# A change to a kernel

A Trainium2 kernel in raw Bass. Each change is traced through the code before it is run; then its result is given, and at the end why.

## The inputs

From the reference program:

~~~python
D_MODEL = 1024
BATCH = 1
SEQ = 256
DEPTH = 1
D_MIX = D_MODEL
ATTN_HEADS = 8
HEAD_DIM = 64
D_ATTN = ATTN_HEADS * HEAD_DIM
CONV_GROUPS = 8
D_CONV = D_MIX - D_ATTN
CONV_WIDTH = 3
IDX_HEADS = 8
IDX_DIM = 64
MAX_TOPK = 256
Q_BLOCK = 128
PEER_HEADS = 8
PEER_KEYS = 128
PEER_EXPERTS = PEER_KEYS * PEER_KEYS
PEER_HALF = 128
PEER_QDIM = 2 * PEER_HALF
PEER_TOPK = 16
EPS = 1e-6
SPLITS = [D_ATTN, D_ATTN, D_ATTN, D_CONV, D_CONV, D_CONV, IDX_HEADS * IDX_DIM, IDX_DIM, IDX_HEADS]
D_IN = sum(SPLITS)
DEPTH_2 = 2
N_Q_HEADS = 8
N_KV_HEADS = 2
ATTN_WIDTH = N_Q_HEADS * HEAD_DIM
KV_WIDTH = N_KV_HEADS * HEAD_DIM
WINDOW = 128
ATTN_BLOCK = 128
GMLP_GROUPS = 4
GMLP_GROUP_DIM = 128
GMLP_WIDTH = GMLP_GROUPS * GMLP_GROUP_DIM
CHUNK = 128
SPLITS_2 = (ATTN_WIDTH, KV_WIDTH, KV_WIDTH, ATTN_WIDTH,
          GMLP_WIDTH, GMLP_WIDTH, GMLP_WIDTH, D_MODEL, D_MODEL)
IN_WIDTH = sum(SPLITS_2)
ALPHA = (2 * DEPTH_2) ** 0.25
BETA = (8 * DEPTH_2) ** -0.25
LN_EPS = 1e-5
def setup_inputs(seed=0):
    out = dict(first_inputs(seed))
    for name, value in second_inputs(seed + 1).items():
        if name != "x":
            out[name + "_2"] = value
    return out
def setup_inputs(seed=0):
    import zlib
    import numpy as np
    out = dict(_drawn_inputs(seed))
    spreads = {}
    factors = {'norm2_w': 3.552,
     'q_norm_w': 8.0,
     'k_norm_w': 8.0,
     'conv_b': 8.0,
     'attn_out_norm_w': 4.049,
     'conv_out_norm_w': 4.512,
     'b_in_2': 8.0,
     'attn_sinks_2': 58.396,
     'gmlp_ln_g_2': 64.0,
     'gmlp_ln_b_2': 64.0,
     'b_spatial_2': 29.177,
     'b_out_2': 3.041}
    for name, (base, spread) in spreads.items():
        noise = np.random.default_rng([zlib.crc32(name.encode()), seed]).standard_normal(out[name].shape)
        drawn = base * np.exp(spread * noise) if base else spread * noise
        out[name] = __import__('jax').numpy.asarray(drawn.astype(out[name].dtype))
    for name, factor in factors.items():
        out[name] = (out[name] * factor).astype(out[name].dtype)
    return out
~~~

## The kernel

This version passes the check below. Parts that the changes do not touch are left out, as marked.

~~~python
from collections import namedtuple
from contextlib import ExitStack
import concourse.bass as bass
from concourse import mybir
ALU = mybir.AluOpType
ACT = mybir.ActivationFunctionType
AX = mybir.AxisListType.X
F32 = mybir.dt.float32
F32R = mybir.dt.float32r
I32 = mybir.dt.int32
U32 = mybir.dt.uint32
P = 128
T = 256
NT = T // P
D = 1024
KC = D // P
HEADS, DH = 8, 64
HC = HEADS * DH // P
TOPK = 64
IDX_SCALE = (64 ** -0.5) * (8 ** -0.5)
ATT_SCALE = DH ** -0.5
EXPERT_HEADS, KEYS, PICKS = 8, 128, 16
LAYERS = 2
ALPHA = (2 * LAYERS) ** 0.25
RMS_EPS, LN_EPS = 1e-6, 1e-5
LOW = -3.0e38
MASKED = -1.0e30
RING = 4
PRING = 4
WUNIT = KC * 256
WPIECE = KC * P
ADA_RING = 5
ADA_TILES = 6 * D // P
ROWS = 8
N1W, N2W, B_ADA, CONV_W, CONV_B, ATT_W, CNV_W, Q_W, K_W, COLS = 0, 8, 16, 64, 76, 80, 84, 88, 89, 90
BQ, BK, BUG, BZG, BZA, BGA, BGG, BOUT, LNG, LNB, LCOLS = 0, 4, 5, 9, 13, 17, 25, 33, 41, 49, 57
RV, RVG, RSP, LROWS = 0, 128, 640, 1152
def halves(name, n=512, chunks=KC, width=256):
    return [(name, at, min(width, n - at), chunks) for at in range(0, n, width)]
UNITS_1 = halves("iq") + [("idx", 0, 136, KC)]
for name in ("q", "k", "v", "cc", "cx", "cb"):
    UNITS_1 += halves(name)
UNITS_1 += halves("out", D)
MIX_UNITS = len(UNITS_1)
for h in range(0, EXPERT_HEADS, 2):
    UNITS_1 += [("sub", h * 2 * KEYS, 4 * KEYS, 1), ("wq", h * 256, 256, KC), ("wq", h * 256 + 256, 256, KC)]
UNITS_2 = halves("q") + [("k", 0, P, KC), ("v", 0, P, KC)] + halves("vg") + halves("ug") + halves("zg") + halves("za") + \
    halves("ga", D) + halves("gg", D) + halves("ba", D, HC) + halves("bg", D, HC) + halves("out", D)
N1, N2 = len(UNITS_1), len(UNITS_2)
Piece = namedtuple("Piece", "unit column chunks place")
def pieces(units):
    out, place = [], 0
    for n, (name, at, width, chunks) in enumerate(units):
        for j in range(width // P):
            out.append(Piece(n, j * P, chunks, place))
            place += 1
        place += name == "idx"
    return out, -(-place // PRING) * PRING
ADA_AFTER = {3: range(16, 21), 6: (21, 22), 7: (23, 24), 8: (25, 26), 9: (27, 28), 18: range(29, 45), 22: range(45, 48)}
PIECES_1, SPAN_1 = pieces(UNITS_1[:MIX_UNITS])
PIECES_2, SPAN_2 = pieces(UNITS_2)
LO_1 = "p" * 21 + "d" * 16
HI_2 = "p" * 4 + "a" * 10 + "pa" * 4 + "a" * 40
LO_2 = "d" * 38 + "p" * 20 + "d" * 4
assert len(LO_1) == len(PIECES_1) and len(LO_2) == len(PIECES_2)
def starts(units):
    at = [0]
    for _, _, width, chunks in units:
        at.append(at[-1] + width * chunks)
    return at
AT_1, AT_2 = starts(UNITS_1), starts(UNITS_2)
EARLY_HEADS = (4, 6, 8)
ROUTE_STEPS = 24
LAYER_STEPS = 32
assert N2 % RING == 0
def head1(h):
    return 2 * (h % 4) + h // 4
class Chain:
    def __init__(self, eng, sem, spare=None):
        self.eng, self.sem, self.base, self.n, self.spare = eng, sem, 0, 0, spare
    def mark(self, ins):
        self.n += 1
        ins.then_inc(self.sem, 1)
    def wait(self, back=0):
        self.eng.wait_ge(self.sem, self.base + self.n - back)
        if self.spare is not None:
            self.eng.sem_inc(self.spare)
    def link(self, ins):
        self.mark(ins)
        self.wait()
    def enter(self, i, per):
        self.start = self.base + self.n
        self.base, self.n, self.per = i * per + self.start, 0, per
    def leave(self, trips):
        assert self.n == self.per, (self.n, self.per)
        self.base, self.n, self.spare = self.start + trips * self.per, 0, None
def build(nc, a, out):
    ctx = ExitStack()
    with ctx:
        def sb(name, shape, dt=F32):
            return ctx.enter_context(nc.sbuf_tensor(name, shape, dt))
        def sem(name):
            return ctx.enter_context(nc.semaphore(name))
        wring = sb("wring", [P, RING, WUNIT])
# ... lines 105 to 134 left out
        flat = rows[:, :, :].rearrange("p r d -> p (r d)")
        class Area:
            def __init__(self, ap, at=0):
                self.ap, self.at = ap, at
            def take(self, n):
                self.at += n
                assert self.at <= self.ap.shape[1]
                return self.ap[:, self.at - n:self.at]
        r1 = Area(flat)
        ada = r1.take(ADA_RING * D).rearrange("p (s d) -> p s d", s=ADA_RING)
        cbc = r1.take(D)
        sq = r1.take(KC * T).rearrange("p (c t) -> p c t", t=T)
        p_buf = [r1.take(HEADS * P), r1.take(HEADS * T)]
        pt_buf = [r1.take(HEADS * P), r1.take(HEADS * T)]
        cc = r1.take(HC * T).rearrange("p (c t) -> p c t", t=T)
        ytok = r1.take(NT * 512).rearrange("p (n f) -> p n f", n=NT)
        w1 = Area(work[:, :])
        iqT = w1.take(HC * T).rearrange("p (c t) -> p c t", t=T)
        ikT = w1.take(T)
        iw = w1.take(NT * HEADS).rearrange("p (n h) -> p n h", n=NT)
        qn = w1.take(HC * T).rearrange("p (c t) -> p c t", t=T)
        kn = w1.take(HC * T).rearrange("p (c t) -> p c t", t=T)
        v1 = w1.take(NT * 512).rearrange("p (n f) -> p n f", n=NT)
# ... lines 158 to 205 left out
        brow = r4.take(LAYERS * LROWS)[0:1].rearrange("o (l n) -> o l n", l=LAYERS)
# ... lines 207 to 215 left out
        def full(ap):
            return ap.bitcast(F32)
        pj = ctx.enter_context(nc.psum_tensor("pj", [P, 2, 512], F32))
        aux = ctx.enter_context(nc.psum_tensor("aux", [P, 6, 512], F32))
        h2_tok = [pj[:, :, :].rearrange("p b n -> p (b n)"), aux[:, 0:2, :].rearrange("p b n -> p (b n)")]
        x_loaded, c_loaded, cols_loaded, par_loaded = sem("x_loaded"), sem("c_loaded"), sem("cols_loaded"), sem("par_loaded")
        w_loaded = [sem(f"w_loaded{s}") for s in range(RING)]
        ada_loaded = [sem(f"ada_loaded{s}") for s in range(ADA_RING)]
        ada_used = sem("ada_used")
        pool_chain, dve_chain, act_chain = sem("pool_chain"), sem("dve_chain"), sem("act_chain")
        pool_spare, dve_spare = sem("pool_spare"), sem("dve_spare")
        const_ready = sem("const_ready")
        c_silu = sem("c_silu")
        squares = sem("squares")
        sums = sem("sums")
        std_ready = sem("std_ready")
        h_ready = sem("h_ready")
# ... lines 233 to 236 left out
        h_split, mix_hi, mix_split = sem("h_split"), sem("mix_hi"), sem("mix_split")
# ... lines 238 to 245 left out
        def at(l, per, k):
            return k if l is None else l * per + k
# ... lines 248 to 251 left out
        queries, queries_out = sem("queries"), sem("queries_out")
        expert_scores, scores_out = sem("expert_scores"), sem("scores_out")
        late_loaded = sem("late_loaded")
# ... lines 255 to 258 left out
        v_loaded = [sem(f"v_loaded{s}") for s in range(ROWS)]
        u_used, v_used = sem("u_used"), sem("v_used")
# ... lines 261 to 274 left out
        def seats(banks):
            out, m = [], 0
            for b, n in enumerate(banks):
                out += [(b, j, m, m + n) for j in range(n)]
                m += n
            return out
        SEATS_1, SEATS_2 = seats(BANKS_1), seats(BANKS_2)
        assert len(SEATS_1) == M1 and len(SEATS_2) == M2
        def chunk_out(m, l=None, width=T):
            b, j, _, _ = (SEATS_1 if l is None else SEATS_2)[m]
            return pj[:, b % 2, j * T:j * T + width]
        def chunk_wait(eng, m, l=None):
            if l is None:
                eng.wait_ge(proj, SEATS_1[m][3])
            else:
                eng.wait_ge(proj, l * M2 + (M1 + SEATS_2[m][3]))
        def done(units, token_major):
            n, out = 0, []
            for name, at, width, _ in units:
                for j in range(width // P):
                    if name not in token_major:
                        n += 1
                        out.append(n)
                    else:
                        n += NT if at and j == 0 else 0
                        out.append(n if at else n + 1)
                n += name == "idx"
            return out
# ... lines 303 to 307 left out
        def bank_free(pe, m, l=None):
            own, at_ = (OWN_1, SEATS_1) if l is None else (OWN_2, SEATS_2)
            b, j, first, _ = at_[m]
            if j == 0 and b >= 2:
                last = at_[first - 1][2]
                who = own[last - 1]
                n = own[:last].count(who)
                taken_ = {"a": taken_act, "d": taken_dve}[who]
                if l is None:
                    pe.wait_ge(taken_, n)
                else:
                    pe.wait_ge(taken_, l * {"a": A2, "d": D2}[who] + {"a": A1, "d": D1}[who] + n)
        def w_wait(eng, n, l=None):
            if l is None:
                eng.wait_ge(w_loaded[n % RING], 16 * (n // RING + 1))
            else:
                eng.wait_ge(w_loaded[(N1 + n) % RING], l * (16 * N2 // RING) + 16 * ((N1 + n) // RING + 1))
        def w_slot(n, l=None):
            _, _, width, chunks = (UNITS_1 if l is None else UNITS_2)[n]
            s = n % RING if l is None else (N1 + n) % RING
            return wring[:, s, 0:chunks * width].rearrange("p (k n) -> p k n", n=width)
        def parts(n, l=None):
            piece = (PIECES_1 if l is None else PIECES_2)[n]
            return [z[:, piece.place % PRING, 0:piece.chunks * P].rearrange("p (k n) -> p k n", n=P) for z in (whi, wlo)]
        def part_pairs(n):
            def at_(k, l):
                s = (PIECES_1 if l is None else PIECES_2)[n].place % PRING
                return [z[:, s:s + 2, k * P:(k + 1) * P] for z in (whi, wlo)]
            return at_
        def piece_of_unit(n, l=None):
            piece = (PIECES_1 if l is None else PIECES_2)[n]
            return w_slot(piece.unit, l)[:, :, piece.column:piece.column + P]
        def split_hi(eng, n, l=None):
            plan, span = (PIECES_1, 0) if l is None else (PIECES_2, SPAN_2)
            if plan[n].column == 0 or (l is not None and HI_2[n - 1] != HI_2[n]):
                w_wait(eng, plan[n].unit, l)
            before = [k for k, z in enumerate(plan) if z.place <= plan[n].place - PRING]
            if before:
                if l is None:
                    eng.wait_ge(proj, DONE_1[before[-1]])
                else:
                    eng.wait_ge(proj, l * M2 + (M1 + DONE_2[before[-1]]))
            elif l is not None:
                last = [k for k, z in enumerate(plan) if z.place <= plan[n].place - PRING + span][-1]
                eng.wait_ge(proj, l * M2 + (M1 + DONE_2[last] - M2))
            if l is None or HI_2[n] == "a":
                nc.scalar.copy(parts(n, l)[0], piece_of_unit(n, l)).then_inc(w_hi["a"], 1)
            else:
                eng.sem_inc(pool_spare)
                eng.tensor_copy(parts(n, l)[0], piece_of_unit(n, l)).then_inc(w_hi["p"], 1)
        def split_lo(eng, who, n, l=None):
            assert (LO_1 if l is None else LO_2)[n] == who
            if l is None:
                eng.wait_ge(w_hi["a"], n + 1)
            else:
                by = HI_2[n]
                eng.wait_ge(w_hi[by], l * HI_2.count(by) + ((len(LO_1) if by == "a" else 0) + HI_2[:n + 1].count(by)))
            hi, lo = parts(n, l)
            eng.tensor_tensor(lo, piece_of_unit(n, l), full(hi), ALU.subtract).then_inc(w_lo[who], 1)
        def split_wait(eng, n, l=None):
            if l is None:
                eng.wait_ge(w_lo[LO_1[n]], LO_1[:n + 1].count(LO_1[n]))
            else:
                who = LO_2[n]
                eng.wait_ge(w_lo[who], l * LO_2.count(who) + (LO_1.count(who) + LO_2[:n + 1].count(who)))
        def last_piece(u, plan):
            return max(n for n, z in enumerate(plan) if z.unit == u)
        def q1(h, t):
            return qn[64 * (h // 4):64 * (h // 4) + 64, h % 4, t * P:(t + 1) * P]
        def k1(h, s):
            return kn[64 * (h // 4):64 * (h // 4) + 64, h % 4, 0:s]
        def q2(h, t):
            return qT[64 * (h // 4):64 * (h // 4) + 64, h % 4, t * P:(t + 1) * P]
        def k2(h, s):
            return kT[64 * (h // 4):64 * (h // 4) + 64, 0:s]
        def probs(buf, t, h):
            s = (t + 1) * P
            return buf[t][:, h * s:(h + 1) * s]
        def probs_T(buf, t, s):
            return buf[t][:, s * HEADS * P:(s + 1) * HEADS * P].rearrange("p (h q) -> p h q", q=P)
        def logit_bank(t, h):
            return aux[:, h // 4, (h % 4) * P:(h % 4 + 1) * P] if t == 0 else \
                aux[:, 2 + h // 2, (h % 2) * T:(h % 2 + 1) * T]
        block = ctx.enter_context(nc.Block())
        @block.sync
        def _(sp):
            sp.dma_start(xT[:, :, :], a["xT"].rearrange("c p t -> p c t")).then_inc(x_loaded, 16)
            def load_ada(n):
                if n >= ADA_RING:
                    sp.wait_ge(ada_used, n - ADA_RING + 1)
                sp.dma_start(ada[:, n % ADA_RING, :], a["w_ada"][n]).then_inc(ada_loaded[n % ADA_RING], 16)
            for n in range(2 * KC):
                load_ada(n)
            for n, (name, at, width, chunks) in enumerate(UNITS_1):
                if n >= RING:
                    was = n - RING
                    if was < MIX_UNITS:
                        split_wait(sp, last_piece(was, PIECES_1))
                        if UNITS_1[was][0] == "idx":
                            sp.wait_ge(proj, DONE_1[last_piece(was, PIECES_1)] + 1)
                    elif UNITS_1[was][0] == "wq":
                        sp.wait_ge(queries, UNITS_1[was][1] // P + 2)
                    else:
                        sp.wait_ge(expert_scores, UNITS_1[was][1] // (2 * KEYS) + 2)
                sp.dma_start(wring[:, n % RING, 0:width * chunks], a["w1"][:, AT_1[n]:AT_1[n + 1]]).then_inc(w_loaded[n % RING], 16)
                for k in ADA_AFTER.get(n, ()):
                    load_ada(k)
            sp.wait_ge(queries, 2 * EXPERT_HEADS)
            sp.wait_ge(expert_scores, EXPERT_HEADS)
            with sp.Fori(0, LAYERS) as l:
                for n, (name, at, width, chunks) in enumerate(UNITS_2):
                    slot = (N1 + n) % RING
                    if n >= RING:
                        split_wait(sp, last_piece(n - RING, PIECES_2), l)
                    else:
                        k = last_piece(n - RING + N2, PIECES_2)
                        who = LO_2[k]
                        sp.wait_ge(w_lo[who], l * LO_2.count(who) + (LO_1.count(who) - LO_2[k + 1:].count(who)))
                    sp.dma_start(wring[:, slot, 0:width * chunks],
                                 a["w2"][bass.ds(l, 1), :, AT_2[n]:AT_2[n + 1]].rearrange("o p n -> (o p) n")).then_inc(w_loaded[slot], 16)
            sp.wait_ge(x_ready, KC * (1 + LAYERS))
            sp.dma_start(out.rearrange("c p t -> p c t"), xT[:, :, :]).then_inc(stored, 16)
            sp.wait_ge(stored, 16)
        @block.gpsimd
        def _(pool):
# ... lines 433 to 436 left out
            pool.memset(ones[:, :], 1.0).then_inc(const_ready, 1)
            pool.memset(zeros[:, 0:1], 0.0).then_inc(u_used, ROWS)
            pool.memset(zeros[:, 1:], 0.0).then_inc(v_used, ROWS)
            pool.memset(mean[:, :], 1.0 / D).then_inc(const_ready, 1)
            chain.link(pool.memset(ident[:, :], 0.0))
# ... lines 442 to 466 left out
            for t in range(NT):
                with pool.Fori(0, EXPERT_HEADS // 2) as i:
                    for par in range(2):
                        pool.wait_ge(routed, 2 * i + (t * EXPERT_HEADS + par + 1))
                        for table, dst, loaded, used in ((a["peer_u"], 0, u_loaded, u_used), (a["peer_v"], ROWS, v_loaded, v_used)):
                            for j in range(PICKS):
                                pool.wait_ge(used, i * (2 * PICKS) + ((t * EXPERT_HEADS + par) * PICKS + j + 1))
                                pool.sem_inc(spare)
                                pool.indirect_dma_start(
                                    out=rows[:, dst + j % ROWS, :], out_offset=None, in_=table,
                                    in_offset=bass.IndirectOffsetOnAxis(ap=expert[par][:, j:j + 1], axis=0)) \
                                    .then_inc(loaded[j % ROWS], 16)
            pool.wait_ge(s_taken, NT * EXPERT_HEADS)
            pool.iota(distance, pattern=[[-1, T]], base=P, channel_multiplier=1).then_inc(bias_iota, 1)
            pool.wait_ge(bias_lin, HEADS)
            chain.link(pool.affine_select(out=bias8[:, :, :], in_=bias8[:, :, :], compare_op=ALU.is_ge, fill=MASKED,
                                          base=P, pattern=[[0, HEADS], [-1, T]], channel_multiplier=1))
            pool.affine_select(out=bias8[:, :, :], in_=bias8[:, :, :], compare_op=ALU.is_ge, fill=MASKED,
                               base=-1, pattern=[[0, HEADS], [1, T]], channel_multiplier=-1).then_inc(bias_ready, 1)
            with pool.Fori(0, LAYERS) as l:
                for n in range(PRING):
                    split_hi(pool, n, l)
                pool.wait_ge(x_ready, l * KC + KC)
                pool.wait_ge(taken_dve, l * D2 + D1)
                pool.sem_inc(spare)
                for c in range(KC):
                    ins = pool.tensor_scalar(xb[:, c, :], xT[:, c, :], ALPHA, None, ALU.mult)
                    ins.then_inc(xb_ready, 1)
# ... lines 495 to 499 left out
        def _(act):
# ... lines 501 to 511 left out
            rounded = [0]
            def round_to(n, l=None):
                for k in range(rounded[0], n):
                    if l is None or HI_2[k] == "a":
                        split_hi(act, k, l)
                rounded[0] = n
# ... lines 518 to 527 left out
            taken = [0]
            def take(dst, func=ACT.Copy, l=None, width=T, sq_to=None, **kw):
                m = taken[0]
                taken[0] += 1
                chunk_wait(act, m, l)
                if sq_to is not None:
                    nc.scalar.activation(sq_to, chunk_out(m, l, width), ACT.Square).then_inc(qk_sq, 1)
                nc.scalar.activation(dst, chunk_out(m, l, width), func, **kw).then_inc(taken_act, 1)
            for c in range(4):
                take(iqT[:, c, :])
# ... lines 538 to 542 left out
            for b in range(6):
                act.wait_ge(idx_raw, b + 1)
                dst = relu[0][:, b * 512:(b + 1) * 512] if b < 2 else relu[1][:, (b - 2) * 512:(b - 1) * 512]
                nc.scalar.activation(dst, aux[:, b, :], ACT.Relu).then_inc(idx_relu, 1)
            for c in range(4):
                take(qn[:, c, :], sq_to=sq[:, c, :])
# ... lines 549 to 554 left out
            def qk_root(n):
                for b in range(2):
                    act.wait_ge(qk_sum, 2 * n + b + 1)
                    nc.scalar.activation(sq[:, 4 * n + 2 * b:4 * n + 2 * b + 2, :].rearrange("p c t -> p (c t)"),
                                         aux[:, 2 * n + b, :], ACT.Sqrt, bias=eps[:, 0:1], scale=1.0 / DH).then_inc(qk_std, 1)
# ... lines 560 to 568 left out
            def exps(s, buf, t, l=None):
                act.wait_ge(s["negmax"], at(l, NT, t + 1))
                for h in range(HEADS):
                    nc.scalar.activation(probs(buf, t, h), probs(buf, t, h), ACT.Exp, bias=smax[:, t, h:h + 1],
                                         accum_out=ssum[:, t, h:h + 1]).then_inc(s["probs"], 1)
            def p_out(s, buf, t, l=None):
                for k in range(t + 1):
                    for hh in range(2):
                        b = 2 * t + 2 * k + hh
                        act.wait_ge(s["p_turned"], at(l, 6, b + 1))
                        nc.scalar.copy(probs_T(buf, t, k)[:, 4 * hh:4 * hh + 4, :].rearrange("p h q -> p (h q)"), aux[:, b, :]) \
                            .then_inc(s["p_out"], 1)
# ... lines 581 to 622 left out
            def next_head(g):
                nc.scalar.copy(s_cur[:, :, :].rearrange("p s k -> p (s k)"),
                               s_all[:, bass.ds(g, 1), :].rearrange("p o k -> p (o k)")).then_inc(s_taken, 1)
            def scored(lo, hi):
                for h in range(lo, hi):
                    for s in range(2):
                        act.wait_ge(queries, 2 * h + s + 1)
                        if h >= 2:
                            act.wait_ge(expert_scores, h - 1)
                        nc.scalar.copy(pq[:, h % 2, s, :], aux[:, 4 + s, 0:T]).then_inc(queries_out, 1)
                    act.wait_ge(expert_scores, h + 1)
                    nc.scalar.copy(s_all[:, h::EXPERT_HEADS, :], aux[:, h % 2, :].rearrange("p (n k) -> p n k", n=NT)).then_inc(scores_out, 1)
            def gates(t, par, i, last=False):
                g = t * EXPERT_HEADS + par
                act.wait_ge(routed, 2 * i + (g + 1))
                nc.scalar.activation(gate, top, ACT.Exp, bias=negtop, accum_out=gate_sum).then_inc(gate_exp, 1)
                if not last:
                    next_head(2 * i + (g + 1))
                act.wait_ge(u_used, i * (2 * PICKS) + ((g + 1) * PICKS + ROWS))
                nc.scalar.activation(act_dots, dots, ACT.Gelu_apprx_tanh).then_inc(dots_act, 1)
            def sums_out(t):
                act.wait_ge(v_used, (t + 1) * EXPERT_HEADS * PICKS + ROWS)
                if t:
                    act.wait_ge(peer_turned, 2 * t)
                for b in range(2):
                    nc.scalar.copy(peer_tok[:, b * 512:(b + 1) * 512], aux[:, 2 + 2 * t + b, :]).then_inc(peer_out, 1)
# ... lines 649 to 651 left out
            scored(1, EARLY_HEADS[0])
            act.wait_ge(scores_out, EARLY_HEADS[0])
            gates(0, 0, 0)
            scored(EARLY_HEADS[0], EARLY_HEADS[1])
            gates(0, 1, 0)
            scored(EARLY_HEADS[1], EARLY_HEADS[2])
            act.wait_ge(scores_out, EXPERT_HEADS)
            with act.Fori(1, EXPERT_HEADS // 2) as i:
                for par in range(2):
                    gates(0, par, i)
            sums_out(0)
            with act.Fori(0, EXPERT_HEADS // 2 - 1) as i:
                for par in range(2):
                    gates(1, par, i)
            for par in range(2):
                gates(1, par, EXPERT_HEADS // 2 - 1, last=par == 1)
            act.wait_ge(s_taken, NT * EXPERT_HEADS)
            act.dma_start(lnv.rearrange("p l k f -> p (l k f)"),
                          a["lnv"].partition_broadcast(P).rearrange("p o d -> p (o d)")).then_inc(late_loaded, 16)
            sums_out(1)
            act.wait_ge(u_used, NT * EXPERT_HEADS * PICKS + ROWS)
            act.dma_start(brow.rearrange("o l n -> o (l n)"), a["brow"]).then_inc(late_loaded, 16)
            def input_hi(l):
                for c in range(KC):
                    act.wait_ge(x_ready, l * KC + (c + 1))
                    nc.scalar.copy(xh[:, c, :], xT[:, c, :]).then_inc(xh_ready, 1)
            input_hi(0)
            with act.Fori(0, LAYERS) as l:
                taken[0] = 0
                def col(n):
                    return lcol[:, bass.ds(l, 1), n:n + 1].rearrange("p o n -> p (o n)")
                rounded[0] = PRING
                for c in range(4):
                    take(qT[:, c, :], ACT.Identity, l, bias=col(BQ + c))
                    if c % 2:
                        round_to(c + 5, l)
                take(kT, ACT.Identity, l, bias=col(BK))
                round_to(9, l)
# ... lines 690 to 755 left out
                    nc.scalar.activation(xT[:, c, :], res[:, c, :], ACT.Identity, bias=col(LNB + c)).then_inc(x_ready, 1)
                input_hi(l + 1)
        @block.tensor
        def _(pe):
            mm = nc.tensor.matmul
            chunk = [0]
            tile = [0]
            def next_unit(l=None):
                n = tile[0]
                tile[0] += 1
                w_wait(pe, n, l)
                return w_slot(n, l)
            def next_unit():
                n = tile[0]
                tile[0] += 1
                w_wait(pe, n)
                return w_slot(n)
            piece = [0]
            def next_pieces(n, l=None):
                first = piece[0]
                piece[0] += n
                for k in range(first, first + n):
                    split_wait(pe, k, l)
                return first
            def by_parts(o, w, x, start=True, stop=True):
                mm(o, w[0], x[0], start=start, stop=False)
                mm(o, w[0], x[1], start=False, stop=False)
                return mm(o, w[1], x[0], start=False, stop=stop)
            def input_parts(ready, count, at=0):
                seen = set()
                def chunk_parts(k):
                    if k not in seen:
                        pe.wait_ge(ready, count(k))
                        seen.add(k)
                    return xh[:, at + k, :], xl[:, at + k, :]
                return chunk_parts
            def whole(x, n, l=None):
                for _ in range(n):
                    hi, lo = parts(next_pieces(1, l), l)
                    chunks = hi.shape[1]
                    m = chunk[0]
                    chunk[0] += 1
                    bank_free(pe, m, l)
                    for k in range(chunks):
                        ins = by_parts(chunk_out(m, l), (hi[:, k, :], lo[:, k, :]), x(k), k == 0, k == chunks - 1)
                    ins.then_inc(proj, 1)
# ... lines 802 to 828 left out
            w = w_slot(2)
            w_wait(pe, 2)
            for t in range(NT):
                for k in range(KC):
# ... lines 833 to 844 left out
            def qk_sums(n):
                pe.wait_ge(qk_sq, 4 * n + 4)
                pe.wait_ge(idx_relu, 2 + 2 * n)
                for b in range(2):
                    mm(aux[:, 2 * n + b, :], blk[:, :], sq[:, 4 * n + 2 * b:4 * n + 2 * b + 2, :].rearrange("p c t -> p (c t)"),
                       start=True, stop=True).then_inc(qk_sum, 1)
# ... lines 851 to 854 left out
            def logits(s, q, k, l=None):
                for t in range(NT):
                    for h in range(HEADS):
                        ins = mm(logit_bank(t, h), q(h, t), k(h, (t + 1) * P), start=True, stop=True)
                        if h % (4 >> t) == (4 >> t) - 1:
                            ins.then_inc(s["logits"], 1)
            def turn_p(s, buf, l=None):
                for t in range(NT):
                    pe.wait_ge(s["probs"], at(l, NT * HEADS, (t + 1) * HEADS))
                    for k in range(t + 1):
                        for h in range(HEADS):
                            b = 2 * t + 2 * k + h // 4
                            ins = nc.tensor.transpose(aux[:, b, (h % 4) * P:(h % 4 + 1) * P], probs(buf, t, h)[:, k * P:(k + 1) * P], ident[:, :])
                            if h % 4 == 3:
                                ins.then_inc(s["p_turned"], 1)
            def sum_v(s, buf, v, l=None):
                for t in range(NT):
                    pe.wait_ge(s["p_out"], at(l, 6, 2 if t == 0 else 6))
                    for h in range(HEADS):
                        for k in range(t + 1):
                            ins = mm(aux[:, t, h * DH:(h + 1) * DH], probs_T(buf, t, k)[:, h, :], v(h, k), start=(k == 0), stop=(k == t))
                    ins.then_inc(s["summed"], 1)
            def turn_y(s, y, l=None):
                for t in range(NT):
                    pe.wait_ge(s["y_ready"], at(l, NT, t + 1))
                    for c in range(HC):
                        ins = nc.tensor.transpose(aux[:, 2 + t, c * P:(c + 1) * P], y[:, t, c * P:(c + 1) * P], ident[:, :])
                    ins.then_inc(s["y_turned"], 1)
# ... lines 883 to 899 left out
            ins.then_inc(sums, 1)
            pe.wait_ge(h_ready, 2 * KC)
            def turn_h2(t):
                for c in range(KC):
                    ins = nc.tensor.transpose(h2_tok[t][:, c * P:(c + 1) * P], hT[:, c, t * P:(t + 1) * P], ident[:, :])
                ins.then_inc(h2_turned, 1)
            tile[0] = MIX_UNITS
            def score_heads(lo, hi):
                for h in range(lo, hi):
                    if h % 2 == 0:
                        sub[0] = next_unit()
                    w = next_unit()
                    for s in range(2):
                        if h:
                            pe.wait_ge(queries_out, 2 * h + s - 1)
                        for k in range(KC):
                            ins = mm(aux[:, 4 + s, 0:T], w[:, k, s * P:(s + 1) * P], hT[:, k, :], start=(k == 0), stop=(k == KC - 1))
                        ins.then_inc(queries, 1)
                    pe.wait_ge(queries_out, 2 * h + 2)
                    if h >= 2:
                        pe.wait_ge(scores_out, h - 1)
                    for t in range(NT):
                        for s in range(2):
                            ins = mm(aux[:, h % 2, (2 * t + s) * KEYS:(2 * t + s + 1) * KEYS], pq[:, h % 2, s, t * P:(t + 1) * P],
                                     sub[0][:, 0, (2 * (h % 2) + s) * KEYS:(2 * (h % 2) + s + 1) * KEYS], start=True, stop=True)
                    ins.then_inc(expert_scores, 1)
            def zero_sums(t):
                for b in range(2):
                    mm(aux[:, 2 + 2 * t + b, :], zeros[:, :], hT[:, 0:2, :].rearrange("p c t -> p (c t)"),
                       start=True, stop=False, skip_group_check=True)
            def sum_rows(t, par, i):
                g = t * EXPERT_HEADS + par
                pe.wait_ge(diag_ready, 2 * i + (g + 1))
                for j in range(PICKS):
                    pe.wait_ge(v_loaded[j % ROWS], i * 64 + 16 * (2 * g + j // ROWS + 1))
                    for b in range(2):
                        ins = mm(aux[:, 2 + 2 * t + b, :], diag[:, j, :], rows[:, ROWS + j % ROWS, b * 512:(b + 1) * 512],
                                 start=False, stop=False, skip_group_check=True)
                    ins.then_inc(v_used, 1)
            def turn_sums(t):
                for b in range(2):
                    pe.wait_ge(peer_out, 2 * t + b + 1)
                    for c in range(4):
                        ins = nc.tensor.transpose(h2_tok[t][:, (4 * b + c) * P:(4 * b + c + 1) * P],
                                                  peer_tok[:, (4 * b + c) * P:(4 * b + c + 1) * P], ident[:, :])
                    ins.then_inc(peer_turned, 1)
# ... lines 946 to 953 left out
            score_heads(EARLY_HEADS[1], EARLY_HEADS[2])
            pe.wait_ge(scores_out, EXPERT_HEADS)
            turn_h2(1)
            with pe.Fori(1, EXPERT_HEADS // 2) as i:
# ... lines 958 to 965 left out
            with pe.Fori(0, LAYERS) as l:
                chunk[0], piece[0] = 0, 0
                pe.wait_ge(const_ready, 10)
                def bias_row(n, width):
                    return brow[:, bass.ds(l, 1), n:n + width].rearrange("o l n -> o (l n)")
                x = input_parts(x_split, lambda k: l * KC + (k + 1))
                whole(x, 4, l)
                whole(x, 1, l)
                pe.wait_ge(late_loaded, 32)
                hi, lo = parts(next_pieces(1, l), l)
                m = chunk[0]
# ... lines 977 to 1017 left out
        def _(dve):
# ... lines 1019 to 1021 left out
            def ada_dots(lo, hi):
                for n in range(lo, hi):
                    dve.wait_ge(ada_loaded[n % ADA_RING], 16 * (n // ADA_RING + 1))
                    tile = ada[:, n % ADA_RING, :]
                    v.tensor_tensor_reduce(tile, tile, cbc, 1.0, 0.0, ALU.mult, ALU.add, mod[:, n:n + 1]).then_inc(ada_used, 1)
            def ada_bias(lo, hi):
                dve.wait_ge(ada_used, hi)
                chain.link(v.tensor_tensor(mod[:, lo:hi], mod[:, lo:hi], cols[:, B_ADA + lo:B_ADA + hi], ALU.add))
            def ada_tiles(lo, hi):
                ada_dots(lo, hi)
                ada_bias(lo, hi)
            def part(n):
                return mod[:, n * KC:(n + 1) * KC]
            def norm(n, weight, scale):
                chain.link(v.tensor_scalar(gain[:, :], part(scale), 1.0, None, ALU.add))
                chain.link(v.tensor_tensor(gain[:, :], gain[:, :], cols[:, weight:weight + KC], ALU.mult))
                dve.wait_ge(std_ready, n + 1)
                chain.link(v.reciprocal(rstd[:, :], rstd[:, :]))
                for c in range(KC):
                    v.scalar_tensor_tensor(hT[:, c, :], xT[:, c, :], gain[:, c:c + 1], rstd[:, :], ALU.mult, ALU.mult).then_inc(h_scaled, 1)
# ... lines 1042 to 1084 left out
            def mask_logits(s, buf, bias, t, l=None):
                for h in range(HEADS):
                    dve.wait_ge(s["logits"], at(l, 6, 2 * t + h // (4 >> t) + 1))
                    if l is not None:
                        dve.sem_inc(spare)
                    chain.mark(v.tensor_tensor_reduce(probs(buf, t, h), logit_bank(t, h), bias(t, h), ATT_SCALE, LOW,
                                                      ALU.add, ALU.max, smax[:, t, h:h + 1]))
                chain.wait()
            lowered = [LO_1.count("p")]
            def low_to(n, l=None):
                for k in range(lowered[0], n):
                    split_lo(dve, "d", k, l)
                lowered[0] = n
# ... lines 1098 to 1104 left out
            def over_sums(s, y, t, l=None):
                chain.link(v.reciprocal(ssum[:, t, :], ssum[:, t, :]))
                dve.wait_ge(s["summed"], at(l, NT, t + 1))
                return v.tensor_tensor(y[:, t, :].rearrange("p (h d) -> p h d", d=DH),
                                       aux[:, t, :].rearrange("p (h d) -> p h d", d=DH),
                                       ssum[:, t, :].unsqueeze(2).broadcast_to([P, HEADS, DH]), ALU.mult)
# ... lines 1111 to 1145 left out
            for c in range(HC):
                dve.wait_ge(mix_hi, NT + c + 1)
                v.tensor_tensor(xl[:, HC + c, :], cc[:, c, :], full(xh[:, HC + c, :]), ALU.subtract).then_inc(mix_split, 1)
            late = 4 * KC
            ada_dots(3 * KC + ADA_RING, late)
# ... lines 1151 to 1162 left out
            def flat2(ap):
                return ap.rearrange("p s k -> p (s k)")
# ... lines 1165 to 1178 left out
            def route(par, i, g):
# ... lines 1180 to 1193 left out
                chain.link(v.tensor_reduce(flat2(picked), rows_, AX, ALU.add))
                v.scalar_tensor_tensor(expert[par], picked[:, 0, :], float(KEYS), picked[:, 1, :], ALU.mult, ALU.add).then_inc(routed, 1)
            for t in range(NT):
                dve.wait_ge(h2_turned, t + 1)
                with dve.Fori(0, EXPERT_HEADS // 2) as i:
                    chain.enter(i, 2 * ROUTE_STEPS)
                    chain.spare = spare
                    for par in range(2):
                        g = t * EXPERT_HEADS + par
                        route(par, i, g)
                        for j in range(PICKS):
                            dve.wait_ge(u_loaded[j % ROWS], i * 64 + 16 * (2 * g + j // ROWS + 1))
                            row = rows[:, j % ROWS, :]
                            v.tensor_tensor_reduce(row, row, h2_tok[t], 1.0, 0.0, ALU.mult, ALU.add, dots[:, j:j + 1]).then_inc(u_used, 1)
                        dve.wait_ge(gate_exp, 2 * i + (g + 1))
                        chain.link(v.reciprocal(gate_inv, gate_sum))
                        dve.wait_ge(dots_act, 2 * i + (g + 1))
                        chain.link(v.scalar_tensor_tensor(weight, act_dots, gate_inv, gate, ALU.mult, ALU.mult))
                        dve.wait_ge(v_used, i * (2 * PICKS) + (g * PICKS + ROWS))
                        v.tensor_tensor(diag, ident[:, :].unsqueeze(1).broadcast_to([P, PICKS, P]),
                                        weight.unsqueeze(2).broadcast_to([P, PICKS, P]), ALU.mult).then_inc(diag_ready, 1)
                chain.leave(EXPERT_HEADS // 2)
            def join(t, b):
                dve.wait_ge(peer_turned, 2 * t + b + 1)
                for c in range(4 * b, 4 * b + 4):
                    x = xT[:, c, t * P:(t + 1) * P]
                    ins = v.scalar_tensor_tensor(x, h2_tok[t][:, c * P:(c + 1) * P], mod[:, 5 * KC + c:5 * KC + c + 1], x, ALU.mult, ALU.add)
                    if t:
                        ins.then_inc(x_ready, 1)
# ... lines 1223 to 1229 left out
            with dve.Fori(0, LAYERS) as l:
                chain.enter(l, LAYER_STEPS)
                chain.spare = spare
                def taken(n):
                    dve.wait_ge(taken_act, l * A2 + (A1 + n))
                def col(n):
                    return lcol[:, bass.ds(l, 1), n:n + 1].rearrange("p o n -> p (o n)")
                lowered[0] = 0
                def merged_low(c):
                    dve.wait_ge(merged_hi, l * KC + (c + 1))
                    v.tensor_tensor(xl[:, c, :], sga[:, c, :], full(xh[:, c, :]), ALU.subtract).then_inc(merged_split, 1)
                low_to(1, l)
                for c in range(KC):
                    dve.wait_ge(xh_ready, l * KC + (c + 1))
# ... lines 1244 to 1280 left out
                        .then_inc(att2["y_done"], 1)
                for t in range(NT):
                    ts = slice(t * P, (t + 1) * P)
                    dve.wait_ge(mixed, l * NT + (t + 1))
                    v.tensor_tensor(ug[:, :, ts], aux[:, 4 + t, :].rearrange("p (c q) -> p c q", q=P), ug[:, :, ts], ALU.mult) \
                        .then_inc(yg_ready, 1)
                low_to(LO_2.index("p"), l)
                for c in range(2 * HC):
                    dve.wait_ge(y_hi, l * 2 * HC + (c + 1))
                    v.tensor_tensor(xl[:, c, :], (ya2T if c < HC else ug)[:, c % HC, :], full(xh[:, c, :]), ALU.subtract).then_inc(y_split, 1)
                taken(A2)
                for c in range(2 * KC):
                    m = A2 + c
# ... lines 1294 to 1319 left out
def kernel(**inputs):
# ... lines 1321 to 1323 left out
    x = {k: np.ascontiguousarray(z) for k, z in inputs.items()}
    def units(plan, w):
        out = []
        for name, at, width, chunks in plan:
            z = w[name][:, at:at + width]
            out.append(z.reshape(chunks, P, width).transpose(1, 0, 2).reshape(P, chunks * width))
        return np.concatenate(out, 1)
    def col(z):
        return z.reshape(-1, P).T
    w_in = x["w_in"]
    part = {n: w_in[:, 512 * i:512 * i + 512] for i, n in enumerate(["q", "k", "v", "cb", "cc", "cx", "iq"])}
# ... lines 1335 to 1339 left out
    def cut(z, n, width):
        return z[..., at2[n]:at2[n] + width]
    arrays = {
        "xT": x["x"][0].T.reshape(KC, P, T),
        "c": x["c"],
        "w_ada": x["w_ada"].T.reshape(ADA_TILES, P, D),
        "w1": units(UNITS_1, part | {
            "idx": np.concatenate([ik, ik, iw], 1), "out": np.concatenate([x["w_out"][:512][order1], x["w_out"][512:]]),
            "wq": x["peer_wq"],
            "sub": x["peer_subkeys"].reshape(2 * EXPERT_HEADS, KEYS, P).transpose(2, 0, 1).reshape(P, -1)}),
        "peer_u": x["peer_u"],
        "peer_v": x["peer_v"],
        "cols": np.concatenate([col(x["norm1_w"]), col(x["norm2_w"]), col(x["b_ada"]), col(x["conv_w"].reshape(-1)), col(x["conv_b"]),
# ... lines 1353 to 1367 left out
    for name, z in arrays.items():
        arrays[name] = z = np.ascontiguousarray(z)
        aps[name] = nc.dram_tensor("in_" + name, z.shape, mybir.dt.from_np(z.dtype), kind="ExternalInput").ap()
    out = nc.dram_tensor("out_T", (KC, P, T), F32, kind="ExternalOutput").ap()
# ... lines 1372 to 1375 left out
~~~

## The check

Each version is built for the chip and then run in the instruction-level simulator with its race detector on. The run must end, and the outputs must be finite and agree with the reference within bounds. A version can fail by a data race, a semaphore race, a deadlock, NaN or inf, wrong values, a read of memory that it has not written, or a refusal by the build. The simulator fills memory that was never written with NaN and refuses most reads of bytes that still belong to an earlier tile.

## Change 1, to the kernel above

~~~diff
--- before.py
+++ after.py
@@ -42,11 +42,16 @@
     UNITS_1 += halves(name)
 UNITS_1 += halves("out", D)
 MIX_UNITS = len(UNITS_1)
-for h in range(0, EXPERT_HEADS, 2):
-    UNITS_1 += [("sub", h * 2 * KEYS, 4 * KEYS, 1), ("wq", h * 256, 256, KC), ("wq", h * 256 + 256, 256, KC)]
+def queries_of(h):
+    return ("wq", h * 2 * KEYS, 2 * KEYS, KC)
+def keys_of(h):
+    return ("sub", h * 2 * KEYS, 4 * KEYS, 1)
+PARKED = (2, 3, 4)
+UNITS_1 += [queries_of(0), queries_of(1), keys_of(0), keys_of(2), queries_of(5), queries_of(6), keys_of(4), keys_of(6), queries_of(7)]
 UNITS_2 = halves("q") + [("k", 0, P, KC), ("v", 0, P, KC)] + halves("vg") + halves("ug") + halves("zg") + halves("za") + \
     halves("ga", D) + halves("gg", D) + halves("ba", D, HC) + halves("bg", D, HC) + halves("out", D)
 N1, N2 = len(UNITS_1), len(UNITS_2)
+ALL_UNITS_1 = UNITS_1 + [queries_of(h) for h in PARKED]
 Piece = namedtuple("Piece", "unit column chunks place")
 def pieces(units):
     out, place = [], 0
@@ -56,20 +61,21 @@
             place += 1
         place += name == "idx"
     return out, -(-place // PRING) * PRING
-ADA_AFTER = {3: range(16, 21), 6: (21, 22), 7: (23, 24), 8: (25, 26), 9: (27, 28), 18: range(29, 45), 22: range(45, 48)}
+ADA_AFTER = {3: range(16, 21), 6: (21, 22), 7: (23, 24), 8: (25, 26), 9: (27, 28), 18: range(29, 34), 22: range(45, 48)}
+ADA_AFTER_PARKED = range(34, 45)
 PIECES_1, SPAN_1 = pieces(UNITS_1[:MIX_UNITS])
 PIECES_2, SPAN_2 = pieces(UNITS_2)
 LO_1 = "p" * 21 + "d" * 16
-HI_2 = "p" * 4 + "a" * 10 + "pa" * 4 + "a" * 40
-LO_2 = "d" * 38 + "p" * 20 + "d" * 4
+HI_2 = "paap" + "a" * 10 + "pa" * 4 + "a" * 40
+LO_2 = "p" + "d" * 37 + "p" * 20 + "d" * 4
 assert len(LO_1) == len(PIECES_1) and len(LO_2) == len(PIECES_2)
 def starts(units):
     at = [0]
     for _, _, width, chunks in units:
         at.append(at[-1] + width * chunks)
     return at
-AT_1, AT_2 = starts(UNITS_1), starts(UNITS_2)
-EARLY_HEADS = (4, 6, 8)
+AT_1, AT_2 = starts(ALL_UNITS_1), starts(UNITS_2)
+EARLY_HEADS = (5, 6, 8)
 ROUTE_STEPS = 24
 LAYER_STEPS = 32
 assert N2 % RING == 0
@@ -148,6 +154,7 @@
         pt_buf = [r1.take(HEADS * P), r1.take(HEADS * T)]
         cc = r1.take(HC * T).rearrange("p (c t) -> p c t", t=T)
         ytok = r1.take(NT * 512).rearrange("p (n f) -> p n f", n=NT)
+        parked = [flat[:, (ROWS + 2 * k) * D:(ROWS + 2 * k + 2) * D] for k in range(len(PARKED))]
         w1 = Area(work[:, :])
         iqT = w1.take(HC * T).rearrange("p (c t) -> p c t", t=T)
         ikT = w1.take(T)
@@ -220,10 +227,11 @@
         h2_tok = [pj[:, :, :].rearrange("p b n -> p (b n)"), aux[:, 0:2, :].rearrange("p b n -> p (b n)")]
         x_loaded, c_loaded, cols_loaded, par_loaded = sem("x_loaded"), sem("c_loaded"), sem("cols_loaded"), sem("par_loaded")
         w_loaded = [sem(f"w_loaded{s}") for s in range(RING)]
+        parked_loaded = [sem(f"parked_loaded{k}") for k in range(len(PARKED))]
         ada_loaded = [sem(f"ada_loaded{s}") for s in range(ADA_RING)]
         ada_used = sem("ada_used")
         pool_chain, dve_chain, act_chain = sem("pool_chain"), sem("dve_chain"), sem("act_chain")
-        pool_spare, dve_spare = sem("pool_spare"), sem("dve_spare")
+        pool_spare, dve_spare, sp_spare = sem("pool_spare"), sem("dve_spare"), sem("sp_spare")
         const_ready = sem("const_ready")
         c_silu = sem("c_silu")
         squares = sem("squares")
@@ -412,13 +420,24 @@
                 sp.dma_start(wring[:, n % RING, 0:width * chunks], a["w1"][:, AT_1[n]:AT_1[n + 1]]).then_inc(w_loaded[n % RING], 16)
                 for k in ADA_AFTER.get(n, ()):
                     load_ada(k)
+                if n == MIX_UNITS - 1:
+                    sp.wait_ge(mix_split, NT + HC)
+                    for k in range(len(PARKED)):
+                        sp.dma_start(parked[k], a["w1"][:, AT_1[N1 + k]:AT_1[N1 + k + 1]]).then_inc(parked_loaded[k], 16)
+                    for k in ADA_AFTER_PARKED:
+                        load_ada(k)
             sp.wait_ge(queries, 2 * EXPERT_HEADS)
             sp.wait_ge(expert_scores, EXPERT_HEADS)
+            sp.wait_ge(v_loaded[ROWS - 1], 16 * NT * EXPERT_HEADS * PICKS // ROWS)
             with sp.Fori(0, LAYERS) as l:
                 for n, (name, at, width, chunks) in enumerate(UNITS_2):
                     slot = (N1 + n) % RING
                     if n >= RING:
-                        split_wait(sp, last_piece(n - RING, PIECES_2), l)
+                        last = last_piece(n - RING, PIECES_2)
+                        if last and PIECES_2[last - 1].unit == n - RING and LO_2[last - 1] != LO_2[last]:
+                            split_wait(sp, last - 1, l)
+                            sp.sem_inc(sp_spare)
+                        split_wait(sp, last, l)
                     else:
                         k = last_piece(n - RING + N2, PIECES_2)
                         who = LO_2[k]
@@ -470,6 +489,8 @@
                         pool.wait_ge(routed, 2 * i + (t * EXPERT_HEADS + par + 1))
                         for table, dst, loaded, used in ((a["peer_u"], 0, u_loaded, u_used), (a["peer_v"], ROWS, v_loaded, v_used)):
                             for j in range(PICKS):
+                                if dst and j < 2 * len(PARKED):
+                                    pool.wait_ge(queries, 2 * PARKED[j // 2] + 2)
                                 pool.wait_ge(used, i * (2 * PICKS) + ((t * EXPERT_HEADS + par) * PICKS + j + 1))
                                 pool.sem_inc(spare)
                                 pool.indirect_dma_start(
@@ -484,8 +505,9 @@
             pool.affine_select(out=bias8[:, :, :], in_=bias8[:, :, :], compare_op=ALU.is_ge, fill=MASKED,
                                base=-1, pattern=[[0, HEADS], [1, T]], channel_multiplier=-1).then_inc(bias_ready, 1)
             with pool.Fori(0, LAYERS) as l:
-                for n in range(PRING):
-                    split_hi(pool, n, l)
+                split_hi(pool, 0, l)
+                split_lo(pool, "p", 0, l)
+                split_hi(pool, 3, l)
                 pool.wait_ge(x_ready, l * KC + KC)
                 pool.wait_ge(taken_dve, l * D2 + D1)
                 pool.sem_inc(spare)
@@ -665,12 +687,12 @@
                     gates(1, par, i)
             for par in range(2):
                 gates(1, par, EXPERT_HEADS // 2 - 1, last=par == 1)
+            sums_out(1)
+            act.wait_ge(u_used, NT * EXPERT_HEADS * PICKS + ROWS)
+            act.dma_start(brow.rearrange("o l n -> o (l n)"), a["brow"]).then_inc(late_loaded, 16)
             act.wait_ge(s_taken, NT * EXPERT_HEADS)
             act.dma_start(lnv.rearrange("p l k f -> p (l k f)"),
                           a["lnv"].partition_broadcast(P).rearrange("p o d -> p (o d)")).then_inc(late_loaded, 16)
-            sums_out(1)
-            act.wait_ge(u_used, NT * EXPERT_HEADS * PICKS + ROWS)
-            act.dma_start(brow.rearrange("o l n -> o (l n)"), a["brow"]).then_inc(late_loaded, 16)
             def input_hi(l):
                 for c in range(KC):
                     act.wait_ge(x_ready, l * KC + (c + 1))
@@ -680,7 +702,8 @@
                 taken[0] = 0
                 def col(n):
                     return lcol[:, bass.ds(l, 1), n:n + 1].rearrange("p o n -> p (o n)")
-                rounded[0] = PRING
+                rounded[0] = 0
+                round_to(PRING, l)
                 for c in range(4):
                     take(qT[:, c, :], ACT.Identity, l, bias=col(BQ + c))
                     if c % 2:
@@ -759,17 +782,6 @@
         def _(pe):
             mm = nc.tensor.matmul
             chunk = [0]
-            tile = [0]
-            def next_unit(l=None):
-                n = tile[0]
-                tile[0] += 1
-                w_wait(pe, n, l)
-                return w_slot(n, l)
-            def next_unit():
-                n = tile[0]
-                tile[0] += 1
-                w_wait(pe, n)
-                return w_slot(n)
             piece = [0]
             def next_pieces(n, l=None):
                 first = piece[0]
@@ -903,12 +915,20 @@
                 for c in range(KC):
                     ins = nc.tensor.transpose(h2_tok[t][:, c * P:(c + 1) * P], hT[:, c, t * P:(t + 1) * P], ident[:, :])
                 ins.then_inc(h2_turned, 1)
-            tile[0] = MIX_UNITS
             def score_heads(lo, hi):
                 for h in range(lo, hi):
                     if h % 2 == 0:
-                        sub[0] = next_unit()
-                    w = next_unit()
+                        n = UNITS_1.index(keys_of(h))
+                        w_wait(pe, n)
+                        sub[0] = w_slot(n)
+                    if h in PARKED:
+                        k = PARKED.index(h)
+                        pe.wait_ge(parked_loaded[k], 16)
+                        w = parked[k].rearrange("p (k n) -> p k n", k=KC)
+                    else:
+                        n = UNITS_1.index(queries_of(h))
+                        w_wait(pe, n)
+                        w = w_slot(n)
                     for s in range(2):
                         if h:
                             pe.wait_ge(queries_out, 2 * h + s - 1)
@@ -1234,7 +1254,7 @@
                     dve.wait_ge(taken_act, l * A2 + (A1 + n))
                 def col(n):
                     return lcol[:, bass.ds(l, 1), n:n + 1].rearrange("p o n -> p (o n)")
-                lowered[0] = 0
+                lowered[0] = 1
                 def merged_low(c):
                     dve.wait_ge(merged_hi, l * KC + (c + 1))
                     v.tensor_tensor(xl[:, c, :], sga[:, c, :], full(xh[:, c, :]), ALU.subtract).then_inc(merged_split, 1)
@@ -1284,7 +1304,7 @@
                     dve.wait_ge(mixed, l * NT + (t + 1))
                     v.tensor_tensor(ug[:, :, ts], aux[:, 4 + t, :].rearrange("p (c q) -> p c q", q=P), ug[:, :, ts], ALU.mult) \
                         .then_inc(yg_ready, 1)
-                low_to(LO_2.index("p"), l)
+                low_to(LO_2.index("p", 1), l)
                 for c in range(2 * HC):
                     dve.wait_ge(y_hi, l * 2 * HC + (c + 1))
                     v.tensor_tensor(xl[:, c, :], (ya2T if c < HC else ug)[:, c % HC, :], full(xh[:, c, :]), ALU.subtract).then_inc(y_split, 1)
@@ -1343,7 +1363,7 @@
         "xT": x["x"][0].T.reshape(KC, P, T),
         "c": x["c"],
         "w_ada": x["w_ada"].T.reshape(ADA_TILES, P, D),
-        "w1": units(UNITS_1, part | {
+        "w1": units(ALL_UNITS_1, part | {
             "idx": np.concatenate([ik, ik, iw], 1), "out": np.concatenate([x["w_out"][:512][order1], x["w_out"][512:]]),
             "wq": x["peer_wq"],
             "sub": x["peer_subkeys"].reshape(2 * EXPERT_HEADS, KEYS, P).transpose(2, 0, 1).reshape(P, -1)}),
~~~

### Trace

1. Hunks in order:
   - UNITS_1 tail: nine units replace twelve. ALL_UNITS_1 adds the queries of heads 2, 3 and 4.
   - ADA_AFTER moves tiles 34..44 behind the parked loads.
   - HI_2 and LO_2: pieces 0..3 change engines.
   - EARLY_HEADS becomes (5, 6, 8).
   - `parked` views rows 8..13 of `flat`; semaphores parked_loaded and sp_spare are new.
   - sync: mix_split wait, parked DMAs, a v_loaded wait, a double split wait.
   - gpsimd: `queries` waits before peer_v gathers; piece 0 gets hi and lo there, piece 3 hi.
   - scalar: brow and lnv DMAs swap; `round_to(PRING, l)` starts from 0.
   - tensor: next_unit goes; units are found by index.
   - vector: lowered starts at 1; `LO_2.index("p", 1)`.
   - host: w1 is packed from ALL_UNITS_1.

2. Unit numbers. The mix has 2 + 1 + 12 + 4 = 19 units. Then 19 q0, 20 q1, 21 k0, 22 k2, 23 q5, 24 q6, 25 k4, 26 k6, 27 q7, so N1 = 28 (before: 31) and N2 = 32. In the layer loop the slot is (28+n)%4. For l=0, n=0, w_wait asks w_loaded[0] for 16*(28//4+1) = 128; slot 0 took units 0,4,..,24, seven loads or 112, and the eighth makes 128. The per-layer step 16*32//4 = 128 fits.

3. Is a ring slot overwritten while read? `was` decides:
   - Unit 23 over 19: queries >= 0+2, head 0 finished.
   - Unit 24 over 20: at=256, queries >= 4, head 1.
   - Unit 25 over 21 (keys 0): expert_scores >= 2, heads 0 and 1.
   - Unit 26 over 22 (keys 2): 512//256+2 = 4, heads 2 and 3.
   - Unit 27 over 23 (q5): 1280//128+2 = 12, head 5.
   - Units 24..27 give way in the layer loop after queries >= 16 and expert_scores >= 8.
   Head 5 still uses sub[0] from unit 25, slot 1, whose next load is layer unit 1. Every overwrite has its wait.

4. Can that order deadlock? Head 0 needs 19 and 21. Heads 2 to 4 need the parked tiles plus 22 and 25. Unit 25 stands behind queries >= 4 and expert_scores >= 2, both met by heads 0 and 1. Head 6 needs 24 and 26, which ask for at most four score groups. Head 7 needs 27, asking for head 5. No unit waits for its own consumer.

5. Parked memory. r1 takes 5 rows ada, 1 cbc, 2 sq, p_buf 1+2 (rows 8..10), pt_buf 1+2 (rows 11..13), cc row 14, ytok row 15. parked[k] covers rows 8+2k and 9+2k, 2048 elements = KC*256. Can attention still read there? The DMAs wait `mix_split, NT + HC` = 6. The HC part follows mix_hi in DVE code, and the NT part by its count belongs to the attention outputs, which lie behind summed and y_turned. Transposes out of p_buf and products out of pt_buf precede those. cc in row 14 is not covered. The producers of the first two increments are left out; the printed count closes it as far as it goes.

6. Does SP waiting on mix_split block the mix? All units up to 18 are already issued then, and ada 29..33 need at most ada_used >= 29. DVE's late call begins at 3*KC+ADA_RING = 29, so those dots are behind it. Tile 34 needs 30, met by `ada_dots(3*KC + ADA_RING, late)` right after the mix_split loop. Unit 19 stood behind tile 44 in the old order too. No cycle.

7. Gathers over parked rows. peer_v slot j%8 is row 8+j. j=0,1 wait queries >= 6, j=2,3 wait 8, j=4,5 wait 10, that is heads 2, 3, 4. `queries` is raised by the last matmul reading the tile, and PE had waited parked_loaded >= 16, so both landing and reading are covered. j=8..13 come later on the same queue, with v_used. Rows 14 and 15 were never parked. Could gpsimd starve PE? The u gathers precede and wait on `routed` and the DVE dots; PE runs `score_heads` to head 4 with ACT's `scored(1, 5)`, neither needing a gather. ACT's gates(0,0,0) comes after scored(1,5). The PE calls in between are partly left out, but the printed ones use EARLY_HEADS.

8. Operands: the DMA into `parked` comes from float32 w1 on SP without a cast, since `ada` shares that tensor and is filled from w_ada the same way. The view (k n) with k=8 gives 256 columns like w_slot. The declaration of rows is left out.

9. HI_2 is 4+10+8+40 = 62 and LO_2 is 1+37+20+4 = 62, matching 62 pieces. Piece 0: gpsimd hi waits its unit and the old proj; split_lo waits w_hi["p"] >= 6l+1, which its own copy gives, so the Q7 cores are ordered by a semaphore. Piece 1: column 128, HI 'p' before 'a', so w_wait runs on ACT. Piece 2 has column 0. Piece 3 differs from piece 2, so gpsimd waits as well. DVE lo of piece 1 waits w_hi["a"] >= 56l+38, and ACT's first layer copy is the 38th. Counts agree.

10. Releasing a layer slot: unit 0 has pieces 0 (p) and 1 (d). The new test sees the difference and waits both. Other engine changes fall at 38 and 58, unit boundaries (gg|ba, and out's third unit), so one wait suffices. For l=1, n=0: piece 55, p: 21+21-2 = 40; done by then 21+1+18 = 40. Correct.

11. Deadlock at the layer start: ACT does input_hi, then pieces 1 and 2, waiting for all earlier proj, which PE has finished by x_ready of that layer. DVE's low_to(1) is empty, then xh parts, then later pieces. PE waits piece 0 from gpsimd. No cycle. low_to now ends at 38. The gpsimd loop for pieces 38..57 and its start are left out; it cannot be judged whether piece 0 is counted twice.

12. v_loaded[7] at the end: two gathers times 16 times 16 groups = 512; the wait is 16*2*8*16//8 = 512. The swapped late DMAs share late_loaded and the printed reader asks for 32, so order is immaterial; each keeps its wait.

13. next_unit is removed and no printed caller remains. `UNITS_1.index` finds unique tuples. The host packs ALL_UNITS_1, and AT_1[28+k] points at the appended heads.

14. Nothing printed fails. The riskiest new access is the gather into rows 8..13, closed by `pool.wait_ge(queries, 2 * PARKED[j // 2] + 2)`. Left over is the unseen gpsimd low loop. The forecast is that the version passes.

Verdict before the run: it passes the check (chance of passing: 81 in 100).

### Result

The version passed the check.

## Why change 1 passed

A near version failed with a data race:

~~~text
RaceCondition: Single-core race (core 0)
WRITE(wring) without proper synchronization with prior op READ(wring) which is Pool instruction #563, but this WRITE is only synchronized with Pool instructions through #559. The current op is SDMA packets on HWDGE queue of SP (qSPDynamicHW) engines 0,1,2,3,4,5,6,7,8,9,10,11,12,13,14,15 (#84 on engine 0).
Prior Instruction I-1411 :  PL TensorTensor wait:S[w_hi_pool]>=R[Pool_tmp_1408] out=[dt.float32r@wlo_set:[[4096, 128], [1, 1024]]] in=[dt.float32@wring_set:[[8192, 128], [256, 8], [1, 128]], dt.float32@whi_set:[[4096, 128], [1, 1024]]] op=AluOpType.subtract  update:S[w_lo_pool]++1
[cut]
~~~

From that version to this one:

~~~diff
--- before.py
+++ after.py
@@ -232,5 +232,5 @@
         ada_used = sem("ada_used")
         pool_chain, dve_chain, act_chain = sem("pool_chain"), sem("dve_chain"), sem("act_chain")
-        pool_spare, dve_spare = sem("pool_spare"), sem("dve_spare")
+        pool_spare, dve_spare, sp_spare = sem("pool_spare"), sem("dve_spare"), sem("sp_spare")
         const_ready = sem("const_ready")
         c_silu = sem("c_silu")
@@ -434,5 +434,9 @@
                     slot = (N1 + n) % RING
                     if n >= RING:
-                        split_wait(sp, last_piece(n - RING, PIECES_2), l)
+                        last = last_piece(n - RING, PIECES_2)
+                        if last and PIECES_2[last - 1].unit == n - RING and LO_2[last - 1] != LO_2[last]:
+                            split_wait(sp, last - 1, l)
+                            sp.sem_inc(sp_spare)
+                        split_wait(sp, last, l)
                     else:
                         k = last_piece(n - RING + N2, PIECES_2)
~~~

Layer unit 0 (`q`, pieces 0 and 1) is now lowered by two engines: `LO_2 = "p" + "d" * 37 + ...` gives piece 0 to Pool and piece 1 to DVE. SP refills that slot with unit 4. `split_wait(sp, last, l)` follows only `w_lo["d"]`, which says nothing of Pool's subtract.

The added test sees `LO_2[last - 1] != LO_2[last]` and first runs `split_wait(sp, last - 1, l)`, that is `w_lo["p"]` >= 21l + 22, before the DMA. The other engine changes, at pieces 38 and 58, fall on unit boundaries, so one wait covers those units.

The near version lacks exactly this. Its message names an SP DMA write to `wring` against Pool instruction #563, a `TensorTensor` subtract updating `w_lo_pool`, with the DMA synchronized only through #559. Its `[256, 8], [1, 128]` input is a 128-column piece of a 256-wide unit; its wait on `w_hi_pool` marks it as piece 0, the only piece with p in both `HI_2` and `LO_2` (the mix pieces wait on `w_hi["a"]`).

In the passing kernel before the change, `"d" * 38` put both pieces on DVE with one counter, so the last piece's wait covered the first.

The rule, from the message and code: an overwrite must be synchronized with every engine's reads of the slot, directly or through another engine's wait.

The trace in hindsight. The forecast was right. Step 10 decided it: it saw piece 0 on p and piece 1 on d and closed the pair with the new double wait; its 40 and 40 recount correctly. One false line, step 1: "pieces 0..3 change engines"; piece 0 changes in `LO_2`, pieces 1 and 2 in `HI_2`, and piece 3 stays p and d. Step 14 ranked the parked gather as riskiest, while the near run's fault sat at step 10's place.

Steps 5, 7, 8 and 11 rested partly on left-out lines: the first mix_split increments, some PE calls, the declaration of `rows`, the Pool low loop. The pass settles those doubts for the simulator; no chip run is shown.

To carry over. When a change moves one piece of a shared buffer slot to another engine, check that the slot's next writer also waits on the counter of every engine whose read the last piece's wait does not cover.
